# A change to a kernel

A Trainium2 kernel in Tile. Each change is traced through the code before it is run; then its result is given, and at the end why.

## The inputs

From the reference program:

~~~python
D_MODEL = 2048
BATCH = 1
SEQ = 512
DEPTH = 1
MEM_LEN = 256
HEAD_DIM = 128
N_CONV_GROUPS = 4
CONV_W = N_CONV_GROUPS * HEAD_DIM
CONV_K = 31
N_FOX_HEADS = 8
FOX_W = N_FOX_HEADS * HEAD_DIM
N_MEM_HEADS = 4
MEM_W = N_MEM_HEADS * HEAD_DIM
MIX_W = CONV_W + FOX_W + MEM_W
Q_BLOCK = 128
EPS = 1e-6
FORGET_BIAS_INIT = 2.0
SPLITS = (
    CONV_W,
    2 * CONV_W,
    3 * CONV_W,
    3 * CONV_W + FOX_W,
    3 * CONV_W + 2 * FOX_W,
    3 * CONV_W + 3 * FOX_W,
    3 * CONV_W + 3 * FOX_W + N_FOX_HEADS,
    3 * CONV_W + 4 * FOX_W + N_FOX_HEADS,
    3 * CONV_W + 4 * FOX_W + N_FOX_HEADS + MEM_W,
)
D_IN = 3 * CONV_W + 4 * FOX_W + N_FOX_HEADS + 2 * MEM_W
kernel_name = "hybrid_conformer_fox_memory_layer"
_drawn_inputs = setup_inputs
def setup_inputs(seed: int = 0) -> dict:
    key = jax.random.key(seed)
    ks = jax.random.split(key, 16)
    n = jax.random.normal
    f32 = jnp.float32
    return {
        "x": n(ks[0], (BATCH, SEQ, D_MODEL), f32),
        "mem": n(ks[1], (BATCH, MEM_LEN, D_MODEL), f32),
        "norm_g": 1.0 + 0.05 * n(ks[2], (DEPTH, D_MODEL), f32),
        "mem_norm_g": 1.0 + 0.05 * n(ks[3], (DEPTH, D_MODEL), f32),
        "w_in": n(ks[4], (DEPTH, D_MODEL, D_IN), f32) * D_MODEL ** -0.5,
        "b_f": FORGET_BIAS_INIT + 0.1 * n(ks[5], (DEPTH, N_FOX_HEADS), f32),
        "conv_w": n(ks[6], (DEPTH, CONV_K, CONV_W), f32) * CONV_K ** -0.5,
        "conv_b": 0.02 * n(ks[7], (DEPTH, CONV_W), f32),
        "conv_ln_g": 1.0 + 0.05 * n(ks[8], (DEPTH, CONV_W), f32),
        "conv_ln_b": 0.02 * n(ks[9], (DEPTH, CONV_W), f32),
        "w_conv_pw": n(ks[10], (DEPTH, CONV_W, CONV_W), f32) * CONV_W ** -0.5,
        "w_mem_kv": n(ks[11], (DEPTH, D_MODEL, 2 * MEM_W), f32) * D_MODEL ** -0.5,
        "w_out": n(ks[12], (DEPTH, MIX_W, D_MODEL), f32) * MIX_W ** -0.5,
        "final_g": 1.0 + 0.05 * n(ks[13], (D_MODEL,), f32),
    }
def setup_inputs(seed=0):
    import zlib
    import numpy as np
    out = dict(_drawn_inputs(seed))
    spreads = {}
    factors = {'norm_g': 2.746,
     'mem_norm_g': 8.0,
     'b_f': 52.72,
     'conv_b': 7.977,
     'conv_ln_g': 5.575,
     'conv_ln_b': 36.416}
    for name, (base, spread) in spreads.items():
        noise = np.random.default_rng([zlib.crc32(name.encode()), seed]).standard_normal(out[name].shape)
        drawn = base * np.exp(spread * noise) if base else spread * noise
        out[name] = __import__('jax').numpy.asarray(drawn.astype(out[name].dtype))
    for name, factor in factors.items():
        out[name] = (out[name] * factor).astype(out[name].dtype)
    return out
~~~

## The kernel

This version passes the check below.

~~~python
import math
from collections import deque
from contextlib import ExitStack
import concourse.bass as bass
import concourse.tile as tile
from concourse import mybir
from concourse._compat import with_exitstack
from concourse.masks import make_identity
F32 = mybir.dt.float32
F32R = mybir.dt.float32r
BF16 = mybir.dt.bfloat16
AF = mybir.ActivationFunctionType
ALU = mybir.AluOpType
AX = mybir.AxisListType
P = 128
S = 512
D = 2048
KT = D // P
NT = S // P
M = 256
MT = M // P
CW = 512
FW = 1024
MW = 512
NH = 8
NM = 4
TAPS = 31
EPS = 1e-6
SC = P ** -0.5
MASKED = -3.0e38
WARM = 16
PLAIN = 1
C_A, C_B, C_G = 0, CW, 2 * CW
F_Q = 3 * CW
F_K = F_Q + FW
F_V = F_K + FW
F_F = F_V + FW
F_G = F_F + NH
M_Q = F_G + FW
M_G = M_Q + MW
@with_exitstack
def hybrid_layer_kernel(
    ctx: ExitStack,
    tc: tile.TileContext,
    x: bass.AP,
    mem: bass.AP,
    norm_g: bass.AP,
    mem_norm_g: bass.AP,
    w_in: bass.AP,
    b_f: bass.AP,
    conv_w: bass.AP,
    conv_b: bass.AP,
    conv_ln_g: bass.AP,
    conv_ln_b: bass.AP,
    w_conv_pw: bass.AP,
    w_mem_kv: bass.AP,
    w_out: bass.AP,
    final_g: bass.AP,
    out: bass.AP,
):
    nc = tc.nc
    x, mem, out = x[0], mem[0], out[0]
    w_in, w_mem_kv, w_out, w_pw = w_in[0], w_mem_kv[0], w_out[0], w_conv_pw[0]
    const = ctx.enter_context(tc.tile_pool(name="const", bufs=1))
    wp = ctx.enter_context(tc.tile_pool(name="wp", bufs=2))
    dr = ctx.enter_context(tc.tile_pool(name="dr", bufs=1, space=bass.MemoryType.DRAM))
    yd = [dr.tile([P, S], F32, name=f"yd{k}") for k in range(KT)]
    ps_pj = ctx.enter_context(tc.tile_pool(name="ps_pj", bufs=5, space=bass.MemoryType.PSUM))
    ps_at = ctx.enter_context(tc.tile_pool(name="ps_at", bufs=3, space=bass.MemoryType.PSUM))
    uid = [0]
    def nm(s):
        uid[0] += 1
        return f"{s}_{uid[0]}"
    def pj(shape=(P, S)):
        return ps_pj.tile(list(shape), F32, tag="pj", name=nm("pj"))
    def at(shape=(P, S)):
        return ps_at.tile(list(shape), F32, tag="at", name=nm("at"))
    def split(hi, lo, src, scale=None):
        if scale is None:
            nc.scalar.copy(hi, src)
            nc.vector.tensor_tensor(lo, src, hi.bitcast(F32), ALU.subtract)
        else:
            nc.scalar.activation(hi, src, AF.Identity, scale=scale)
            nc.vector.scalar_tensor_tensor(
                lo, src, scale, hi.bitcast(F32), ALU.mult, ALU.subtract
            )
    def mm3(o, a, b, start, stop):
        (ah, al), (bh, bl) = a, b
        nc.tensor.matmul(o, ah, bh, start=start, stop=False)
        nc.tensor.matmul(o, ah, bl, start=False, stop=False)
        nc.tensor.matmul(o, al, bh, start=False, stop=stop)
    bg = deque()
    def background(n):
        for _ in range(min(n, len(bg))):
            bg.popleft()()
    def raw_tile(n, c):
        return wp.tile([P, n, c], F32, tag="raw", name=nm("raw"), bufs=6)
    def operand(src, out=None):
        if out is None:
            out = tuple(
                wp.tile(list(src.shape), F32R, tag=t, name=nm(t), bufs=3) for t in ("whi", "wlo")
            )
        split(*out, src)
        return out
    def weights(src, n, c, raw=None, hold=None):
        half = n // 2
        src = src.rearrange("(k p) f -> p k f", p=P)
        parts = []
        for j in range(2):
            rows = slice(j * half, (j + 1) * half)
            r = raw_tile(half, c) if raw is None else raw[:, rows, :]
            nc.sync.dma_start(out=r, in_=src[:, rows, :])
            parts.append(operand(r, tuple(t[:, rows, :] for t in hold) if hold else None))
        return lambda k: tuple(t[:, k % half, :] for t in parts[k // half])
    ident = const.tile([P, P], F32, name="ident")
    make_identity(nc, ident)
    mean_r = const.tile([P, P], F32R, name="mean_r")
    half_neg = const.tile([P, 1], F32, name="half_neg")
    nc.vector.memset(half_neg, -0.5)
    NROW = 2 * KT + 3 * (CW // P)
    cols = const.tile([P, NROW], F32, name="cols")
    cwt = const.tile([P, CW // P, TAPS], F32, name="cwt")
    bf_t = const.tile([NH, 1], F32, name="bf_t")
    ccol = const.tile([P, NT, NH], F32, name="ccol")
    LO = 32
    c_parts = const.tile([LO + NH, S], F32R, name="c_parts")
    nc.vector.memset(c_parts.bitcast(F32), 0.0)
    sel = const.tile([LO + NH, NH], F32R, name="sel")
    nc.vector.memset(sel.bitcast(F32), 0.0)
    for r in (0, LO):
        nc.vector.tensor_copy(sel[r : r + NH, :], ident[r : r + NH, r : r + NH])
    hpool = ctx.enter_context(ExitStack())
    ht = hpool.enter_context(tc.tile_pool(name="ht", bufs=1, side="right"))
    hs_ = [tuple(ht.tile([P, 2, S], F32R, name=f"h{w}{g}") for w in "hl") for g in range(KT // 2)]
    h_hi = [hs_[k // 2][0][:, k % 2, :] for k in range(KT)]
    h_lo = [hs_[k // 2][1][:, k % 2, :] for k in range(KT)]
    mpool = ctx.enter_context(ExitStack())
    mkv = mpool.enter_context(tc.tile_pool(name="mkv", bufs=1, side="right"))
    mk = [mkv.tile([P, NM, M], F32R, name=f"mk{i}") for i in range(2)]
    mv = [mkv.tile([P, MT, MW], F32R, name=f"mv{i}") for i in range(2)]
    with tc.tile_pool(name="start", bufs=1) as st:
        m_hi = [st.tile([P, M], F32R, name=f"mh{k}") for k in range(KT)]
        m_lo = [st.tile([P, M], F32R, name=f"ml{k}") for k in range(KT)]
        mean_f = st.tile([P, P], F32, name="mean_f")
        nc.vector.memset(mean_f, 1.0 / CW)
        nc.vector.tensor_copy(mean_r, mean_f)
        mgain = st.tile([KT, P], F32, name="mgain")
        nc.sync.dma_start(out=mgain, in_=mem_norm_g[0].rearrange("(k p) -> k p", p=P))
        pt = at((P, P))
        for _ in range(WARM):
            nc.tensor.transpose(pt, ident, ident)
        def load_small():
            small = st.tile([NROW - KT, P], F32, name="small")
            r = 0
            for src in (norm_g[0], conv_b[0], conv_ln_g[0], conv_ln_b[0]):
                k = src.shape[0] // P
                nc.gpsimd.dma_start(out=small[r : r + k, :], in_=src.rearrange("(k p) -> k p", p=P))
                r += k
            cwr = st.tile([TAPS, CW], F32, name="cwr")
            nc.gpsimd.dma_start(out=cwr, in_=conv_w[0])
            nc.gpsimd.dma_start(out=bf_t, in_=b_f.rearrange("o h -> h o"))
            return small, cwr
        mrow = [st.tile([P, D], F32, tag="rows", name=f"mr{t}", bufs=4) for t in range(MT)]
        xrows = []
        def load_x(t):
            xrows.append(st.tile([P, D], F32, tag="rows", name=f"xr{t}", bufs=4))
            nc.sync.dma_start(out=xrows[t], in_=x[t * P : (t + 1) * P, :])
        def sum_squares(rs, xt):
            junk = st.tile([P, D], BF16, tag="junk", name=nm("junk"), bufs=1)
            nc.scalar.activation(junk, xt, AF.Square, accum_out=rs)
        def rstd(rs):
            nc.vector.tensor_scalar(rs, rs, 1.0 / D, EPS, ALU.mult, ALU.add)
            nc.gpsimd.tensor_tensor(
                rs, rs, half_neg[:, 0:1].to_broadcast(list(rs.shape)), ALU.pow
            )
        def norm_x(t):
            rs = st.tile([P, 1], F32, tag="rs", name=nm("rs"), bufs=4)
            sum_squares(rs, xrows[t])
            rstd(rs)
            nc.vector.tensor_scalar(xrows[t], xrows[t], rs, None, ALU.mult)
        QC = D // 4
        os_ = [pj() for _ in range(MT)]
        wvs = []
        for q in range(4):
            qs = slice(q * QC, (q + 1) * QC)
            for t in range(MT):
                nc.sync.dma_start(out=mrow[t][:, qs], in_=mem[t * P : (t + 1) * P, qs])
            raw = None
            if q >= 2:
                raw = st.tile([P, D], F32, tag="rows", name=f"rv{q}", bufs=4)
                raw = raw.rearrange("p (k f) -> p k f", f=MW)
            wvs.append(weights(w_mem_kv[q * QC : (q + 1) * QC, MW : 2 * MW], 4, MW, raw))
            if q == 0:
                small, cwr = load_small()
                pt = at((P, KT))
                nc.tensor.transpose(pt, mgain, ident[:KT, :KT])
                nc.vector.tensor_copy(cols[:, :KT], pt)
            for k in range(4 * q, 4 * q + 4):
                pt = at((P, M))
                for t in range(MT):
                    nc.tensor.transpose(
                        pt[:, t * P : (t + 1) * P], mrow[t][:, k * P : (k + 1) * P], ident
                    )
                split(m_hi[k], m_lo[k], pt, scale=cols[:, k : k + 1])
            for kk in range(4):
                k = 4 * q + kk
                for t in range(MT):
                    sl = slice(t * P, (t + 1) * P)
                    mm3(os_[t], (m_hi[k][:, sl], m_lo[k][:, sl]), wvs[q](kk), k == 0, k == KT - 1)
        rsm = st.tile([P, MT], F32, name="rsm")
        for t in range(MT):
            sum_squares(rsm[:, t : t + 1], mrow[t])
        rstd(rsm)
        diag = st.tile([P, MT, P], F32, name="diag")
        for t in range(MT):
            nc.vector.tensor_scalar(diag[:, t, :], ident, rsm[:, t : t + 1], None, ALU.mult)
            split(mv[0][:, t, :], mv[1][:, t, :], os_[t], scale=rsm[:, t : t + 1])
        ones = st.tile([P, P], F32, name="ones")
        nc.vector.memset(ones, 1.0)
        rbc = st.tile([P, M], F32, name="rbc")
        pt = at((P, NROW - KT))
        nc.tensor.transpose(pt, small, ident[: NROW - KT, : NROW - KT])
        nc.vector.tensor_copy(cols[:, KT:], pt)
        def x_column(k):
            pt = (at, pj)[k % 2]()
            for t in range(NT):
                nc.tensor.transpose(
                    pt[:, t * P : (t + 1) * P], xrows[t][:, k * P : (k + 1) * P], ident
                )
            split(h_hi[k], h_lo[k], pt, scale=cols[:, KT + k : KT + k + 1])
        for h in range(NM):
            wk = weights(w_mem_kv[:, h * P : (h + 1) * P], KT, P)
            load_x(h)
            norm_x(h)
            o = pj((P, M))
            for k in range(KT):
                mm3(o, wk(k), (m_hi[k], m_lo[k]), k == 0, k == KT - 1)
                if h == NM - 1:
                    x_column(k)
            if h == 0:
                pt = at((P, M))
                for t in range(MT):
                    nc.tensor.matmul(
                        pt[:, t * P : (t + 1) * P], ones, diag[:, t, :], start=True, stop=True
                    )
                nc.vector.tensor_copy(rbc, pt)
            kt = st.tile([P, M], F32, tag="kt", name=nm("kt"), bufs=1)
            nc.vector.tensor_tensor(kt, o, rbc, ALU.mult)
            split(mk[0][:, h, :], mk[1][:, h, :], kt)
        pt = at((P, (CW // P) * TAPS))
        for c in range(CW // P):
            nc.tensor.transpose(
                pt[:, c * TAPS : (c + 1) * TAPS], cwr[:, c * P : (c + 1) * P], ident[:TAPS, :TAPS]
            )
        nc.vector.tensor_copy(cwt.rearrange("p c j -> p (c j)"), pt)
    conv_b_c = lambda c: cols[:, 2 * KT + c : 2 * KT + c + 1]
    ln_g_c = lambda c: cols[:, 2 * KT + 4 + c : 2 * KT + 5 + c]
    ln_b_c = lambda c: cols[:, 2 * KT + 8 + c : 2 * KT + 9 + c]
    def project(f0, per=0):
        w = weights(w_in[:, f0 : f0 + P], KT, P)
        o = pj()
        for k in range(KT):
            mm3(o, w(k), (h_hi[k], h_lo[k]), k == 0, k == KT - 1)
        background(per)
        return o
    def silu_of(pool, o, tag, bufs):
        sg = pool.tile([P, S], F32, tag=tag, name=nm(tag), bufs=bufs)
        nc.scalar.activation(sg, o, AF.Sigmoid)
        nc.vector.tensor_tensor(sg, o, sg, ALU.mult)
        return sg
    NC = CW // P
    PAD = TAPS - 1
    with tc.tile_pool(name="conv", bufs=1, reuse_waits="tile") as cp:
        cs = [tuple(cp.tile([P, S], F32R, name=f"cs{w}{c}") for w in "hl") for c in range(NC)]
        acc = [cp.tile([P, S], F32, tag=f"acc{c}", name=f"acc{c}") for c in range(NC)]
        def taps_of(c, up):
            a = acc[c]
            def first():
                nc.vector.tensor_scalar(
                    a, up[:, 0:S], cwt[:, c, 0:1], conv_b_c(c), ALU.mult, ALU.add
                )
            def tap(j):
                return lambda: nc.vector.scalar_tensor_tensor(
                    a, up[:, j : j + S], cwt[:, c, j : j + 1], a, ALU.mult, ALU.add
                )
            bg.append(first)
            bg.extend(tap(j) for j in range(1, TAPS))
        def conv_in(c):
            oa = project(C_A + c * P, 6)
            ob = project(C_B + c * P, 6)
            up = cp.tile([P, PAD + S], F32, tag="up", name=nm("up"), bufs=3)
            nc.gpsimd.memset(up[:, 0:PAD], 0.0)
            sg = cp.tile([P, S], F32, tag="sgb", name=nm("sgb"), bufs=2)
            nc.scalar.activation(sg, ob, AF.Sigmoid)
            nc.vector.tensor_tensor(up[:, PAD:], oa, sg, ALU.mult)
            taps_of(c, up)
        def mem_query(ma, h):
            o = project(M_Q + h * P, 7)
            qh = ma.tile([P, S], F32R, tag="qh", name=nm("qh"), bufs=1)
            ql = ma.tile([P, S], F32R, tag="ql", name=nm("ql"), bufs=1)
            split(qh, ql, o)
            return qh, ql
        def mem_probs(ma, h, q):
            qh, ql = q
            pr = []
            for i2 in range(2):
                sp = at((P, 2, M))
                for j in range(2):
                    sl = slice((2 * i2 + j) * P, (2 * i2 + j + 1) * P)
                    mm3(sp[:, j, :], (qh[:, sl], ql[:, sl]), (mk[0][:, h, :], mk[1][:, h, :]), True, True)
                ng = ma.tile([P, 2], F32, tag="ng", name=nm("ng"), bufs=4)
                nc.vector.tensor_reduce(ng, sp, AX.X, ALU.max, negate=True)
                nc.vector.tensor_scalar(ng, ng, SC, None, ALU.mult)
                pp = ma.tile([P, 2, M], F32, tag="pp", name=nm("pp"), bufs=2)
                sm = ma.tile([P, 2], F32, tag="sm", name=nm("sm"), bufs=4)
                for j in range(2):
                    nc.scalar.activation(
                        pp[:, j, :], sp[:, j, :], AF.Exp,
                        bias=ng[:, j : j + 1], scale=SC, accum_out=sm[:, j : j + 1],
                    )
                nc.vector.reciprocal(sm, sm)
                for j in range(2):
                    nc.vector.tensor_scalar(pp[:, j, :], pp[:, j, :], sm[:, j : j + 1], None, ALU.mult)
                pr.append(pp)
            return pr
        def mem_attend(ma, h, pr, gate):
            pts = []
            for mt in range(MT):
                tp = at()
                for i in range(NT):
                    nc.tensor.transpose(
                        tp[:, i * P : (i + 1) * P], pr[i // 2][:, i % 2, mt * P : (mt + 1) * P], ident
                    )
                th = ma.tile([P, S], F32R, tag="th", name=nm("th"), bufs=2)
                tl = ma.tile([P, S], F32R, tag="tl", name=nm("tl"), bufs=2)
                split(th, tl, tp)
                pts.append((th, tl))
            ov = at()
            for mt in range(MT):
                hs = slice(h * P, (h + 1) * P)
                mm3(ov, (mv[0][:, mt, hs], mv[1][:, mt, hs]), pts[mt], mt == 0, mt == MT - 1)
            nc.vector.tensor_tensor(gate, ov, gate, ALU.mult)
            nc.gpsimd.dma_start(out=yd[12 + h], in_=gate)
        fgs = {}
        def forget_logits(fg):
            wf = fg.tile([P, KT, NH], F32, name="wf")
            nc.gpsimd.dma_start(
                out=wf, in_=w_in[:, F_F : F_F + NH].rearrange("(k p) f -> p k f", p=P)
            )
            wfs = fg.tile([P, KT, P], F32R, name="wfs")
            nc.gpsimd.memset(wfs.bitcast(F32), 0.0)
            split(wfs[:, :, 0:NH], wfs[:, :, NH : 2 * NH], wf)
            fo = pj()
            for k in range(KT):
                nc.tensor.matmul(fo, wfs[:, k, :], h_hi[k], start=k == 0, stop=False)
                nc.tensor.matmul(fo, wfs[:, k, :], h_lo[k], start=False, stop=k == KT - 1)
            f2 = fg.tile([2 * NH, S], F32, name="f2")
            nc.vector.tensor_copy(f2, fo[: 2 * NH, :])
            fl = fg.tile([NH, S], F32, name="fl")
            nc.gpsimd.dma_start(out=fl, in_=f2[NH : 2 * NH, :])
            fgs.update(f2=f2, fl=fl)
        def log_sigmoid(fg):
            z, e = fgs["f2"][:NH, :], fgs["fl"]
            nc.vector.tensor_tensor(z, z, e, ALU.add)
            nc.vector.tensor_scalar(z, z, bf_t, None, ALU.add)
            nc.vector.scalar_tensor_tensor(e, z, -1.0, z, ALU.mult, ALU.max)
            nc.scalar.activation(e, e, AF.Exp, scale=-1.0)
            u = fg.tile([NH, S], F32, name="u")
            nc.vector.tensor_scalar(u, e, 1.0, None, ALU.add)
            lu = fg.tile([NH, S], F32, name="lu")
            nc.scalar.activation(lu, u, AF.Ln)
            nc.vector.scalar_tensor_tensor(e, u, -1.0, e, ALU.add, ALU.subtract)
            nc.vector.reciprocal(u, u)
            nc.vector.tensor_tensor(e, e, u, ALU.mult)
            nc.vector.tensor_tensor(lu, lu, e, ALU.subtract)
            HALF = S // 2
            cs = [fg.tile([NH, HALF + S], F32, name=f"cs{i}") for i in range(2)]
            for t in cs:
                nc.vector.memset(t[:, :HALF], 0.0)
            nc.vector.scalar_tensor_tensor(cs[0][:, HALF:], z, 0.0, lu, ALU.min, ALU.subtract)
            cur, step = 0, 1
            def double(a, b, step):
                return lambda: nc.vector.tensor_tensor(
                    b[:, HALF:], a[:, HALF:], a[:, HALF - step : HALF - step + S], ALU.add
                )
            adds = []
            while step < S:
                adds.append(double(cs[cur], cs[1 - cur], step))
                cur, step = 1 - cur, 2 * step
            c = cs[cur][:, HALF:]
            adds.append(lambda: split(c_parts[:NH], c_parts[LO:], c))
            fgs["c"] = c
            for f in reversed(adds):
                bg.appendleft(f)
        def forget_columns():
            c = fgs["c"]
            pc = at((P, NT * NH))
            for i in range(NT):
                nc.tensor.transpose(
                    pc[:, i * NH : (i + 1) * NH], c[:, i * P : (i + 1) * P], ident[:NH, :NH]
                )
            nc.vector.tensor_copy(ccol.rearrange("p i h -> p (i h)"), pc)
        conv_in(0)
        with tc.tile_pool(name="fg", bufs=1, reuse_waits="tile") as fg:
            forget_logits(fg)
            conv_in(1)
            log_sigmoid(fg)
            conv_in(2)
            forget_columns()
        conv_in(3)
        with tc.tile_pool(name="matt", bufs=1, reuse_waits="tile") as ma:
            gates = []
            def conv_gate(c):
                tag, bufs = ("sgb", 2) if c < 2 else (f"acc{c}", 1)
                gates.append(silu_of(cp, project(C_G + c * P), tag, bufs))
            def spare():
                return cp.tile([P, PAD + S], F32, tag="up", name=nm("up"), bufs=3)[:, :S]
            def over_channels(total):
                hi, lo = cs[0]
                split(hi, lo, total)
                m = pj()
                nc.tensor.matmul(m, mean_r, hi, start=True, stop=False)
                nc.tensor.matmul(m, mean_r, lo, start=False, stop=True)
                return m
            def centre():
                total = spare()
                nc.vector.tensor_tensor(total, acc[0], acc[1], ALU.add)
                for c in range(2, NC):
                    nc.vector.tensor_tensor(total, total, acc[c], ALU.add)
                mu = over_channels(total)
                for c in range(NC):
                    nc.vector.tensor_tensor(acc[c], acc[c], mu, ALU.subtract)
            def normalise():
                total, sq = spare(), spare()
                nc.vector.tensor_tensor(total, acc[0], acc[0], ALU.mult)
                for c in range(1, NC):
                    nc.vector.tensor_tensor(sq, acc[c], acc[c], ALU.mult)
                    nc.vector.tensor_tensor(total, total, sq, ALU.add)
                var = over_channels(total)
                ve, rs = spare(), spare()
                nc.vector.tensor_scalar(ve, var, EPS, None, ALU.add)
                nc.scalar.activation(rs, ve, AF.Ln)
                nc.scalar.activation(rs, rs, AF.Exp, scale=-0.5)
                nc.vector.tensor_tensor(ve, ve, rs, ALU.mult)
                nc.vector.scalar_tensor_tensor(ve, ve, -0.5, rs, ALU.mult, ALU.mult)
                nc.vector.scalar_tensor_tensor(rs, ve, 1.5, rs, ALU.add, ALU.mult)
                for c in range(NC):
                    nc.vector.tensor_tensor(acc[c], acc[c], rs, ALU.mult)
                for c in range(NC):
                    a = acc[c]
                    sg = spare()
                    nc.scalar.activation(sg, a, AF.Sigmoid, bias=ln_b_c(c), scale=ln_g_c(c))
                    nc.vector.tensor_scalar(a, a, ln_g_c(c), ln_b_c(c), ALU.mult, ALU.add)
                    nc.vector.tensor_tensor(a, a, sg, ALU.mult)
                    split(*cs[c], a)
            pending = None
            for h in range(NM):
                q = mem_query(ma, h)
                if pending:
                    mem_attend(ma, *pending)
                if h == NM - 1:
                    background(len(bg))
                    centre()
                gate = silu_of(ma, project(M_G + h * P, 8), "mgate", 2)
                if h == NM - 1:
                    normalise()
                pending = (h, mem_probs(ma, h, q), gate)
            conv_gate(0)
            mem_attend(ma, *pending)
        mpool.close()
        spool = hpool.enter_context(
            tc.tile_pool(name="sums", bufs=1, side="right", reuse_waits="tile")
        )
        sums = [
            [tuple(spool.tile([P, 2, M], F32R, name=f"s{i}{w}{g}") for w in "hl") for g in range(4)]
            for i in range(3)
        ]
        def quarter(g, feature, token):
            sl = slice(token * M, (token + 1) * M)
            return tuple(t[:, :, sl] for t in hs_[g + 4 * feature])
        tpool = ctx.enter_context(ExitStack())
        stmp = tpool.enter_context(tc.tile_pool(name="stmp", bufs=1, reuse_waits="tile"))
        def tmp(tag):
            return stmp.tile([P, 2, M], F32, tag=tag, name=nm(tag), bufs=1)
        def whole(out, parts):
            hi, lo = parts
            nc.vector.tensor_tensor(out, hi.bitcast(F32), lo.bitcast(F32), ALU.add)
        def first_sums(g):
            t1, t2, t3 = tmp("t1"), tmp("t2"), tmp("t3")
            whole(t1, quarter(g, 0, 1))
            whole(t2, quarter(g, 1, 1))
            nc.vector.tensor_tensor(t2, t1, t2, ALU.add)
            split(*sums[0][g], t2)
            whole(t3, quarter(g, 0, 0))
            nc.vector.tensor_tensor(t1, t3, t1, ALU.subtract)
            split(*sums[2][g], t1)
            nc.vector.tensor_tensor(t2, t2, t3, ALU.subtract)
            split(*sums[1][g], t2)
        def last_sum(g, t1, t2):
            whole(t1, quarter(g, 1, 0))
            whole(t2, sums[1][g])
            nc.vector.tensor_tensor(t1, t1, t2, ALU.subtract)
            split(*quarter(g, 0, 1), t1)
        for c in range(1, NC):
            conv_gate(c)
            if c < 3:
                first_sums(2 * c - 2)
                first_sums(2 * c - 1)
        os_ = [pj() for _ in range(NC)]
        wpw = weights(w_pw, NC, CW)
        for k in range(NC):
            wh, wl = wpw(k)
            for c in range(NC):
                cs_ = slice(c * P, (c + 1) * P)
                mm3(os_[c], (wh[:, cs_], wl[:, cs_]), cs[k], k == 0, k == NC - 1)
        for c in range(NC):
            nc.vector.tensor_tensor(gates[c], os_[c], gates[c], ALU.mult)
            nc.gpsimd.dma_start(out=yd[c], in_=gates[c])
        tpool.close()
    with tc.tile_pool(name="fox", bufs=1, reuse_waits="tile") as fx:
        pth = [fx.tile([P, max(S - j * P, M)], F32R, name=f"pth{j}") for j in range(NT)]
        ptl = [fx.tile([P, max(S - j * P, M)], F32R, name=f"ptl{j}") for j in range(NT)]
        nc.vector.memset(pth[NT - 1][:, 0:P].bitcast(F32), 0.0)
        nc.vector.memset(ptl[NT - 1][:, 0:P].bitcast(F32), 0.0)
        a11 = [quarter(g, 0, 0) for g in range(4)]
        a12 = [quarter(g, 1, 0) for g in range(4)]
        a22 = [quarter(g, 1, 1) for g in range(4)]
        s4 = [quarter(g, 0, 1) for g in range(4)]
        s1, s2, s3 = sums
        def plus(o, p, q):
            with tc.high_priority():
                nc.vector.tensor_tensor(o, p, q, ALU.add)
        def less(o, p, q):
            nc.vector.tensor_tensor(o, p, q, ALU.subtract)
        def kept(src, tag):
            t = fx.tile([P, M], F32, tag=tag, name=nm(tag), bufs=2)
            with tc.high_priority():
                nc.scalar.copy(t, src)
            return t
        def pair(fa, fb):
            HK = KT // 2
            def load(f0, half):
                r = raw_tile(HK, P)
                rows = slice(half * HK * P, (half + 1) * HK * P)
                nc.sync.dma_start(
                    out=r, in_=w_in[rows, f0 : f0 + P].rearrange("(k p) f -> p k f", p=P)
                )
                return r
            def product(o, w, a, start=False):
                wh, wl = operand(w)
                for k in range(HK):
                    ah, al = (t[:, k % 2, :] for t in a[k // 2])
                    for i, (p, q) in enumerate(((wh, ah), (wh, al), (wl, ah))):
                        nc.tensor.matmul(
                            o, p[:, k, :], q, start=start and k == 0 and i == 0,
                            stop=k == HK - 1 and i == 2, skip_group_check=True,
                        )
            b11, b12, b22, b21 = load(fa, 0), load(fb, 0), load(fb, 1), load(fa, 1)
            x1, zo, x2 = (pj((P, M)) for _ in range(3))
            product(x1, b11, a11, start=True)
            yield
            p1 = kept(x1, "p1")
            less(b11, b12, b11)
            product(zo, b11, s1, start=True)
            p5 = kept(zo, "p5")
            less(b11, b22, b11)
            product(x2, b11, s2, start=True)
            plus(x2, x2, p1)
            u2 = kept(x2, "u2")
            product(x1, b21, a12)
            product(zo, b22, s4)
            less(b12, b22, b12)
            product(x2, b12, s3)
            col = fx.tile([P, S], F32, tag="col", name=nm("col"), bufs=2)
            plus(col[:, M:], x2, p5)
            plus(col[:, :M], zo, u2)
            less(b21, b21, b11)
            yield
            product(x2, b21, a22)
            yield (x1, x2), col
        def parts(tag):
            return tuple(fx.tile([P, S], F32R, tag=tag + w, name=nm(tag)) for w in "hl")
        def halves(t):
            return [t[:, :M], t[:, M:]]
        def queries_keys(xs, col):
            q, k = parts("fq"), parts("fk")
            split(*k, col)
            for x_, hi, lo in zip(xs, halves(q[0]), halves(q[1])):
                split(hi, lo, x_)
            return q, k
        def gate_values(xs, col):
            gate = fx.tile([P, S], F32, tag="fgate", name=nm("fgate"), bufs=2)
            for x_, g in zip(xs, halves(gate)):
                nc.scalar.activation(g, x_, AF.Sigmoid)
                nc.vector.tensor_tensor(g, x_, g, ALU.mult)
            vp = at()
            for j in range(NT):
                sl = slice(j * P, (j + 1) * P)
                nc.tensor.transpose(vp[:, sl], col[:, sl], ident)
            v = tuple(fx.tile([P, NT, P], F32R, tag=t, name=nm(t)) for t in ("vh", "vl"))
            split(*v, vp.rearrange("p (j d) -> p j d", d=P))
            return gate, v
        def probs(h, q, k):
            cb = at()
            nc.tensor.matmul(cb, sel[:, h : h + 1].to_broadcast([LO + NH, P]), c_parts, start=True, stop=True)
            res = []
            for i in range(NT):
                n = (i + 1) * P
                sl = slice(i * P, n)
                b = fx.tile([P, n], F32, tag=f"b{i}", name=nm("b"))
                nc.scalar.activation(b, cb[:, :n], AF.Identity, scale=-1.0, bias=ccol[:, i, h : h + 1])
                nc.gpsimd.affine_select(
                    out=b[:, sl], in_=b[:, sl], pattern=[[-1, P]], compare_op=ALU.is_ge,
                    fill=MASKED, base=0, channel_multiplier=1,
                )
                w = max(n, M)
                sp = at((P, w))
                mm3(sp, (q[0][:, sl], q[1][:, sl]), (k[0][:, :w], k[1][:, :w]), True, True)
                nc.vector.scalar_tensor_tensor(b, sp[:, :n], SC, b, ALU.mult, ALU.add)
                ng = fx.tile([P, 1], F32, tag="ng", name=nm("ng"), bufs=4)
                nc.vector.tensor_reduce(ng, b, AX.X, ALU.max, negate=True)
                sm = fx.tile([P, 1], F32, tag="sm", name=nm("sm"), bufs=4)
                nc.scalar.activation(b, b, AF.Exp, bias=ng, accum_out=sm)
                nc.vector.reciprocal(sm, sm)
                nc.vector.tensor_scalar(b, b, sm, None, ALU.mult)
                res.append(b)
            return res
        def attend(h, v, pr, gate):
            vh, vl = v
            ov = at()
            for j in range(NT):
                n = S - j * P
                tp = at((P, n))
                for i in range(j, NT):
                    nc.tensor.transpose(
                        tp[:, (i - j) * P : (i - j + 1) * P], pr[i][:, j * P : (j + 1) * P], ident
                    )
                w = max(n, M)
                split(pth[j][:, w - n :], ptl[j][:, w - n :], tp)
            for j in range(NT):
                w = max(S - j * P, M)
                mm3(
                    ov[:, S - w :], (vh[:, j, :], vl[:, j, :]), (pth[j], ptl[j]),
                    j == 0, j == NT - 1,
                )
            nc.vector.tensor_tensor(gate, ov, gate, ALU.mult)
            nc.gpsimd.dma_start(out=yd[4 + h], in_=gate)
        pr = {}
        def after_qk(h):
            return lambda xs, col: pr.update({h: probs(h, *queries_keys(xs, col))})
        def after_gv(h):
            def f(xs, col):
                gate, v = gate_values(xs, col)
                attend(h, v, pr.pop(h), gate)
            return f
        def plain_pair(fa, fb):
            oa, ob = project(fa), project(fb)
            yield
            col = fx.tile([P, S], F32, tag="col", name=nm("col"), bufs=2)
            nc.scalar.copy(col, ob)
            yield
            yield halves(oa), col
        work = []
        for h in range(NH):
            work.append((F_Q + h * P, F_K + h * P, after_qk(h)))
            work.append((F_G + h * P, F_V + h * P, after_gv(h)))
        before = None
        for i, (fa, fb, then) in enumerate(work + [(None, None, None)]):
            if fa is not None:
                steps = (plain_pair if i < PLAIN else pair)(fa, fb)
                next(steps)
            if i == PLAIN - 1:
                for g in range(4):
                    t1, t2 = (
                        fx.tile([P, 2, M], F32, tag="col", name=nm("t"), bufs=2) for _ in range(2)
                    )
                    last_sum(g, t1, t2)
            if before:
                before[1](*next(before[0]))
            if fa is not None:
                next(steps)
                before = (steps, then)
    hpool.close()
    with tc.tile_pool(name="outp", bufs=1, side="right", reuse_waits="tile") as op:
        order = [0, 1, 2, 3, 12, 13, 14, 15, 4, 5, 6, 7, 8, 9, 10, 11]
        ys = {}
        def parts_of(ks):
            for k in ks:
                ys[k] = tuple(op.tile([P, S], F32R, name=f"y{w}{k}") for w in "hl")
        parts_of(order[:8])
        res = [op.tile([P, D], F32, name=f"res{t}") for t in range(NT)]
        first = True
        for k in order:
            yf = op.tile([P, S], F32, tag="yf", name=nm("yf"), bufs=8)
            if k == order[8]:
                parts_of(order[8:])
            nc.sync.dma_start(out=yf, in_=yd[k])
            split(*ys[k], yf)
        gb = op.tile([P, D], F32, name="gb")
        def residual():
            for t in range(NT):
                nc.sync.dma_start(out=res[t], in_=x[t * P : (t + 1) * P, :])
            nc.sync.dma_start(out=gb, in_=final_g[None, :].to_broadcast([P, D]))
        sst = [op.tile([P, 5], F32, name=f"sst{t}") for t in range(NT)]
        NB = D // S
        for n in range(NB):
            cs_ = slice(n * S, (n + 1) * S)
            final = n == NB - 1
            os_ = [pj() for _ in range(NT)] if n % 2 == 0 else [pj()] + [at() for _ in range(NT - 1)]
            def chunk(q, hold=None):
                k0 = order[4 * q]
                return weights(w_out[k0 * P : (k0 + 4) * P, cs_], 4, S, hold=hold)
            def product(t, q, kk, w):
                yh, yl = ys[order[4 * q] + kk]
                sl = slice(t * P, (t + 1) * P)
                mm3(os_[t], (yh[:, sl], yl[:, sl]), w(kk), q == 0 and kk == 0, q == 3 and kk == 3)
            for q in range(2 if final else 4):
                w = chunk(q)
                for kk in range(4):
                    for t in range(NT):
                        product(t, q, kk, w)
                if n == 0 and q == 1:
                    residual()
            if final:
                held = [op.tile([P, 4, S], F32R, name=nm("held")) for _ in range(2)]
                ws = [chunk(2), chunk(3, held)]
            for t in range(NT):
                if final:
                    for q in (2, 3):
                        for kk in range(4):
                            product(t, q, kk, ws[q - 2])
                rt = res[t][:, cs_]
                nc.vector.tensor_tensor(rt, rt, os_[t], ALU.add)
                junk = op.tile([P, S], F32, tag="junk2", name=nm("junk2"), bufs=2)
                nc.scalar.activation(junk, rt, AF.Square, accum_out=sst[t][:, n : n + 1])
                if not final:
                    nc.vector.tensor_tensor(rt, rt, gb[:, cs_], ALU.mult)
                    if n == NB - 2:
                        nc.vector.tensor_reduce(sst[t][:, NB : NB + 1], sst[t][:, : NB - 1], AX.X, ALU.add)
                        nc.vector.tensor_scalar(
                            sst[t][:, NB : NB + 1], sst[t][:, NB : NB + 1], EPS * D, None, ALU.add
                        )
                    continue
                rs = op.tile([P, 1], F32, tag="frs", name=nm("frs"), bufs=4)
                nc.vector.tensor_scalar(
                    rs, sst[t][:, n : n + 1], sst[t][:, NB : NB + 1], 1.0 / D, ALU.add, ALU.mult
                )
                nc.gpsimd.tensor_tensor(rs, rs, half_neg, ALU.pow)
                nc.vector.tensor_tensor(rt, rt, gb[:, cs_], ALU.mult)
                for part in range(NB):
                    ps = slice(part * S, (part + 1) * S)
                    if part % 2 == 0:
                        nc.vector.tensor_scalar(res[t][:, ps], res[t][:, ps], rs, None, ALU.mult)
                    else:
                        nc.scalar.activation(res[t][:, ps], res[t][:, ps], AF.Copy, scale=rs)
                    nc.sync.dma_start(out=out[t * P : (t + 1) * P, ps], in_=res[t][:, ps])
_INS = [
    'x', 'mem', 'norm_g', 'mem_norm_g', 'w_in', 'b_f', 'conv_w', 'conv_b', 'conv_ln_g',
    'conv_ln_b', 'w_conv_pw', 'w_mem_kv', 'w_out', 'final_g',
]
_OUTS = [((1, S, D), 'float32')]
def kernel(**inputs):
    import numpy as _np
    import concourse.bacc as _bacc
    import concourse.tile as _tile
    from concourse import mybir as _mybir
    from concourse.bass_utils import run_bass_kernel_spmd as _run
    nc = _bacc.Bacc("TRN2", target_bir_lowering=False, num_devices=1)
    arrays, args = {}, []
    for name in _INS:
        a = _np.ascontiguousarray(inputs[name])
        arrays[f"in_{name}_dram"] = a
        args.append(nc.dram_tensor(f"in_{name}_dram", a.shape, _mybir.dt.from_np(a.dtype), kind="ExternalInput").ap())
    for i, (shape, dtype) in enumerate(_OUTS):
        dt = _mybir.dt.from_np(_np.dtype(dtype))
        args.append(nc.dram_tensor(f"out_{i}_dram", shape, dt, kind="ExternalOutput").ap())
    with _tile.TileContext(nc, schedule_with_timeline_sim=True) as tc:
        hybrid_layer_kernel(tc, *args)
    r = _run(nc, [arrays], core_ids=[0])
    return r.results[0]["out_0_dram"]
~~~

## The check

Each version is built for the chip and then run in the instruction-level simulator with its race detector on. The run must end, and the outputs must be finite and agree with the reference within bounds. A version can fail by a data race, a semaphore race, a deadlock, NaN or inf, wrong values, a read of memory that it has not written, or a refusal by the build. The simulator fills memory that was never written with NaN and refuses most reads of bytes that still belong to an earlier tile. Tile gives a tile its slot at its first write; tiles of one tag take their slots in the order in which the code first writes them, while other ready work may be reordered; a deadlock over slots is found when the kernel is built.

## Change 1, to the kernel above

~~~diff
--- before.py
+++ after.py
@@ -129,9 +129,11 @@
     nc.vector.memset(sel.bitcast(F32), 0.0)
     for r in (0, LO):
         nc.vector.tensor_copy(sel[r : r + NH, :], ident[r : r + NH, r : r + NH])
-    hpool = ctx.enter_context(ExitStack())
-    ht = hpool.enter_context(tc.tile_pool(name="ht", bufs=1, side="right"))
-    hs_ = [tuple(ht.tile([P, 2, S], F32R, name=f"h{w}{g}") for w in "hl") for g in range(KT // 2)]
+    ht = ctx.enter_context(tc.tile_pool(name="ht", bufs=1, side="right", reuse_waits="tile"))
+    hs_ = [
+        tuple(ht.tile([P, 2, S], F32R, tag=f"h{w}{g}", name=f"h{w}{g}") for w in "hl")
+        for g in range(KT // 2)
+    ]
     h_hi = [hs_[k // 2][0][:, k % 2, :] for k in range(KT)]
     h_lo = [hs_[k // 2][1][:, k % 2, :] for k in range(KT)]
     mpool = ctx.enter_context(ExitStack())
@@ -468,11 +470,11 @@
             conv_gate(0)
             mem_attend(ma, *pending)
         mpool.close()
-        spool = hpool.enter_context(
+        spool = ctx.enter_context(
             tc.tile_pool(name="sums", bufs=1, side="right", reuse_waits="tile")
         )
         sums = [
-            [tuple(spool.tile([P, 2, M], F32R, name=f"s{i}{w}{g}") for w in "hl") for g in range(4)]
+            [tuple(spool.tile([P, 2, M], F32R, tag=f"s{i}{w}{g}", name=f"s{i}{w}{g}") for w in "hl") for g in range(4)]
             for i in range(3)
         ]
         def quarter(g, feature, token):
@@ -517,6 +519,43 @@
             nc.vector.tensor_tensor(gates[c], os_[c], gates[c], ALU.mult)
             nc.gpsimd.dma_start(out=yd[c], in_=gates[c])
         tpool.close()
+    order = [0, 1, 2, 3, 12, 13, 14, 15, 4, 5, 6, 7, 8, 9, 10, 11]
+    NB = D // S
+    ys = {}
+    ahead = deque()
+    chunks = deque((n, q) for n in range(NB) for q in range(4))
+    def queued(dst, src):
+        tc.keep_in_program_order(nc.sync.dma_start(out=dst, in_=src))
+    def room_h(w, g):
+        return ht.tile([P, 2, S], F32R, tag=f"h{w}{g}", name=nm("rh"))
+    def room_s(i, w, g, dt=F32R):
+        return spool.tile([P, S], dt, tag=f"s{i}{w}{g}", name=nm("rs"))
+    def y_parts(k):
+        i = order.index(k)
+        if i < 8:
+            ys[k] = tuple(room_s(1 + i // 4, w, i % 4) for w in "hl")
+        else:
+            t = room_h("hl"[i % 2], (i - 8) // 2)
+            ys[k] = (t[:, 0, :], t[:, 1, :])
+        return ys[k]
+    def load_ys(ks):
+        for i, k in enumerate(ks):
+            yf = room_s(0, "hl"[i % 2], i % 8 // 2, F32)
+            queued(yf, yd[k])
+            split(*y_parts(k), yf)
+    def load_chunk():
+        if not chunks:
+            return
+        n, q = chunks.popleft()
+        for j in range(2):
+            r = raw_tile(2, S)
+            k0 = order[4 * q] + 2 * j
+            src = w_out[k0 * P : (k0 + 2) * P, n * S : (n + 1) * S]
+            queued(r, src.rearrange("(k p) f -> p k f", p=P))
+            ahead.append(r)
+    def chunk(hold=(None, None)):
+        parts = [operand(ahead.popleft(), hold[j]) for j in range(2)]
+        return lambda k: tuple(t[:, k % 2, :] for t in parts[k // 2])
     with tc.tile_pool(name="fox", bufs=1, reuse_waits="tile") as fx:
         pth = [fx.tile([P, max(S - j * P, M)], F32R, name=f"pth{j}") for j in range(NT)]
         ptl = [fx.tile([P, max(S - j * P, M)], F32R, name=f"ptl{j}") for j in range(NT)]
@@ -644,7 +683,10 @@
                     j == 0, j == NT - 1,
                 )
             nc.vector.tensor_tensor(gate, ov, gate, ALU.mult)
-            nc.gpsimd.dma_start(out=yd[4 + h], in_=gate)
+            if h < NH - 1:
+                nc.gpsimd.dma_start(out=yd[4 + h], in_=gate)
+            else:
+                split(*y_parts(4 + h), gate)
         pr = {}
         def after_qk(h):
             return lambda xs, col: pr.update({h: probs(h, *queries_keys(xs, col))})
@@ -675,85 +717,90 @@
                         fx.tile([P, 2, M], F32, tag="col", name=nm("t"), bufs=2) for _ in range(2)
                     )
                     last_sum(g, t1, t2)
+            else_ = fa is None
+            if else_:
+                load_chunk()
+                load_ys(order[:8])
+                load_chunk()
+                load_chunk()
+                load_ys(order[8:15])
             if before:
                 before[1](*next(before[0]))
             if fa is not None:
                 next(steps)
                 before = (steps, then)
-    hpool.close()
-    with tc.tile_pool(name="outp", bufs=1, side="right", reuse_waits="tile") as op:
-        order = [0, 1, 2, 3, 12, 13, 14, 15, 4, 5, 6, 7, 8, 9, 10, 11]
-        ys = {}
-        def parts_of(ks):
-            for k in ks:
-                ys[k] = tuple(op.tile([P, S], F32R, name=f"y{w}{k}") for w in "hl")
-        parts_of(order[:8])
-        res = [op.tile([P, D], F32, name=f"res{t}") for t in range(NT)]
-        first = True
-        for k in order:
-            yf = op.tile([P, S], F32, tag="yf", name=nm("yf"), bufs=8)
-            if k == order[8]:
-                parts_of(order[8:])
-            nc.sync.dma_start(out=yf, in_=yd[k])
-            split(*ys[k], yf)
-        gb = op.tile([P, D], F32, name="gb")
-        def residual():
-            for t in range(NT):
-                nc.sync.dma_start(out=res[t], in_=x[t * P : (t + 1) * P, :])
-            nc.sync.dma_start(out=gb, in_=final_g[None, :].to_broadcast([P, D]))
+    with tc.tile_pool(name="outp", bufs=1, reuse_waits="tile") as op:
         sst = [op.tile([P, 5], F32, name=f"sst{t}") for t in range(NT)]
-        NB = D // S
+        rss = [op.tile([P, 1], F32, name=f"rs{t}") for t in range(NT)]
+        junks = [op.tile([P, S], F32, name=f"junk{i}") for i in range(2)]
+        res = [op.tile([P, NB, S], F32, name=f"res{t}") for t in range(NT - 1)]
+        wide = [
+            [ht.tile([P, 2, S], F32, tag=f"h{w}{g}", name=nm("wide")) for w in "hl"] for g in (4, 5)
+        ]
+        def res_(t, n):
+            return res[t][:, n, :] if t < NT - 1 else wide[0][n // 2][:, n % 2, :]
+        def gain(n):
+            return wide[1][n // 2][:, n % 2, :]
+        def load_residual(t):
+            if t < NT - 1:
+                queued(res[t].rearrange("p n f -> p (n f)"), x[t * P : (t + 1) * P, :])
+                return
+            for j in range(2):
+                sl = slice(2 * j * S, 2 * (j + 1) * S)
+                if t < NT:
+                    src = x[t * P : (t + 1) * P, sl]
+                else:
+                    src = final_g[None, sl].to_broadcast([P, 2 * S])
+                queued(wide[t - NT + 1][j].rearrange("p n f -> p (n f)"), src)
+        later = deque(range(NT + 1))
         for n in range(NB):
-            cs_ = slice(n * S, (n + 1) * S)
             final = n == NB - 1
             os_ = [pj() for _ in range(NT)] if n % 2 == 0 else [pj()] + [at() for _ in range(NT - 1)]
-            def chunk(q, hold=None):
-                k0 = order[4 * q]
-                return weights(w_out[k0 * P : (k0 + 4) * P, cs_], 4, S, hold=hold)
             def product(t, q, kk, w):
                 yh, yl = ys[order[4 * q] + kk]
                 sl = slice(t * P, (t + 1) * P)
                 mm3(os_[t], (yh[:, sl], yl[:, sl]), w(kk), q == 0 and kk == 0, q == 3 and kk == 3)
             for q in range(2 if final else 4):
-                w = chunk(q)
+                w = chunk()
+                load_chunk()
+                if later:
+                    load_residual(later.popleft())
                 for kk in range(4):
                     for t in range(NT):
                         product(t, q, kk, w)
-                if n == 0 and q == 1:
-                    residual()
             if final:
-                held = [op.tile([P, 4, S], F32R, name=nm("held")) for _ in range(2)]
-                ws = [chunk(2), chunk(3, held)]
+                ws = [chunk(), chunk([(room_h("h", g), room_h("l", g)) for g in (6, 7)])]
             for t in range(NT):
                 if final:
                     for q in (2, 3):
                         for kk in range(4):
                             product(t, q, kk, ws[q - 2])
-                rt = res[t][:, cs_]
+                rt = res_(t, n)
                 nc.vector.tensor_tensor(rt, rt, os_[t], ALU.add)
-                junk = op.tile([P, S], F32, tag="junk2", name=nm("junk2"), bufs=2)
+                junk = junks[t % 2]
                 nc.scalar.activation(junk, rt, AF.Square, accum_out=sst[t][:, n : n + 1])
                 if not final:
-                    nc.vector.tensor_tensor(rt, rt, gb[:, cs_], ALU.mult)
+                    nc.vector.tensor_tensor(rt, rt, gain(n), ALU.mult)
                     if n == NB - 2:
                         nc.vector.tensor_reduce(sst[t][:, NB : NB + 1], sst[t][:, : NB - 1], AX.X, ALU.add)
                         nc.vector.tensor_scalar(
                             sst[t][:, NB : NB + 1], sst[t][:, NB : NB + 1], EPS * D, None, ALU.add
                         )
                     continue
-                rs = op.tile([P, 1], F32, tag="frs", name=nm("frs"), bufs=4)
+                rs = rss[t]
                 nc.vector.tensor_scalar(
                     rs, sst[t][:, n : n + 1], sst[t][:, NB : NB + 1], 1.0 / D, ALU.add, ALU.mult
                 )
                 nc.gpsimd.tensor_tensor(rs, rs, half_neg, ALU.pow)
-                nc.vector.tensor_tensor(rt, rt, gb[:, cs_], ALU.mult)
+                nc.vector.tensor_tensor(rt, rt, gain(n), ALU.mult)
                 for part in range(NB):
                     ps = slice(part * S, (part + 1) * S)
+                    rp = res_(t, part)
                     if part % 2 == 0:
-                        nc.vector.tensor_scalar(res[t][:, ps], res[t][:, ps], rs, None, ALU.mult)
+                        nc.vector.tensor_scalar(rp, rp, rs, None, ALU.mult)
                     else:
-                        nc.scalar.activation(res[t][:, ps], res[t][:, ps], AF.Copy, scale=rs)
-                    nc.sync.dma_start(out=out[t * P : (t + 1) * P, ps], in_=res[t][:, ps])
+                        nc.scalar.activation(rp, rp, AF.Copy, scale=rs)
+                    nc.sync.dma_start(out=out[t * P : (t + 1) * P, ps], in_=rp)
 _INS = [
     'x', 'mem', 'norm_g', 'mem_norm_g', 'w_in', 'b_f', 'conv_w', 'conv_b', 'conv_ln_g',
     'conv_ln_b', 'w_conv_pw', 'w_mem_kv', 'w_out', 'final_g',
~~~

### Trace

1. The hunks, in order.
   - Hunk 1: `ht` moves onto `ctx`, gets `reuse_waits="tile"`, and its 16 tiles get tags `hh0`..`hl7` (bufs 1, [P, 2, S], 4 KiB per partition).
   - Hunk 2: `sums` moves onto `ctx`; its 24 tiles get tags `s{i}{w}{g}` (2 KiB each).
   - Hunk 3: helpers `queued`, `room_h`, `room_s`, `y_parts`, `load_ys`, `load_chunk`, `chunk`, with queues `ahead` and `chunks`.
   - Hunk 4: the last head splits `gate` directly into y parts, with no trip through `yd[11]`.
   - Hunk 5: the extra trip of the work loop prefetches weight chunks and ys. The output section puts `res`, `junks`, `rss` in `outp`, and puts the last residual row and the gain in `wide` (tags of h4, l4, h5, l5). `load_residual` runs once per chunk from `later`.

2. Pool order. On the right side `ht` is opened first, then `mkv`, which `mpool.close()` ends, and then `sums`. Both surviving pools stay open until `ctx` unwinds. `spool` is entered inside the conv block but on `ctx`, so it outlives that block, and `room_s` finds it. This closes on `spool = ctx.enter_context(`. The output pool now opens on the left after `fox` has gone. It holds three residual rows of 8 KiB, two junk tiles of 2 KiB and small columns, less than the removed pool held, so no space sum is needed.

3. Which y goes where? In `y_parts`, i = 0..3 takes `room_s(1, w, i)`, i = 4..7 takes `room_s(2, w, i-4)`. i = 8 takes h0, 9 takes l0, 14 takes h3 and 15 takes l3. No tag is taken twice. [P, S] has the same bytes as [P, 2, M].
   Are the old owners finished? s2 and s3 are last read by `product(x2, b11, s2)` and `product(x2, b12, s3)`. `hs_[0..3]` serve `a11` and `s4`, last read by `product(zo, b22, s4)`. All of these precede the second `yield` of the last pair, reached at i = 15. The only product left is `product(x2, b21, a22)`, which reads `hs_[4..7]`. None of the y slots overlaps it.

4. The yf staging. The first `load_ys` writes eight tiles tagged s0 (h and l, g 0..3), formerly `s1`, whose last read `product(zo, b11, s1)` is past. The second call takes seven again, each after the split of its predecessor. `order[8:15]` is 4..10. `yd[10]` is written by head 6's attend, which runs at i = 14, before these loads at i = 16. Head 7 is k = 11, index 15, filled by `split(*y_parts(4 + h), gate)` when `before[1]` runs. All sixteen entries of `ys` therefore exist.

5. Raw slots. The tag has six. The last pair holds b11, b12, b22, b21. Three `load_chunk` calls write six raw tiles: the first two fit beside the pair, the next three follow b11, b12, b22, and the sixth follows b21. The reader of b21 is `operand(w)` in the pending product, traced afterwards.
   Could this be a slot cycle? That split runs on ScalarE and VectorE and needs only b21 and a whi/wlo slot, none of which depends on a queued load. The loads behind the sixth tile on the sync queue do wait, and their splits stand earlier in the text than b21's. Ready work may be reordered, though, so b21's split can be placed first. What `tc.keep_in_program_order` constrains beyond the DMA it is given is not printed. On the printed lines no cycle is forced.

6. Chunk counts. `chunks` has 16 entries. Three are prefetched, so `ahead` holds six tiles. Each trip pops two and loads two. The loop makes 4 + 4 + 4 + 2 = 14 trips; the thirteenth loads the last entry and the fourteenth returns at `if not chunks`. Two chunks then remain for `ws`, four tiles, matching the two `chunk` calls. The rows agree: `k0 = order[4 * q] + 2 * j` with `k % 2` and `k // 2` gives kk = 0..3 in order. The held pair goes to h6, l6, h7, l7, shape [P, 2, S], equal to the raw tile, with old readers traced already.

7. The residual rows. Are `res_(t, n)` and `gain(n)` written before they are read? `later = deque(range(NT + 1))` holds 0, 1, 2, 3, 4. One is popped per trip of `for q in range(2 if final else 4)`.
   - n = 0, q = 0: `load_residual(0)`, res0.
   - n = 0, q = 1: `load_residual(1)`, res1.
   - n = 0, q = 2: `load_residual(2)`, res2.
   - n = 0, q = 3: `load_residual(3)`, where t = NT - 1 and `t < NT`, so x rows 384..511 go into `wide[0]`.
   - n = 1, q = 0: `load_residual(4)`, `final_g` into `wide[1]`.

   All four residual rows are traced before the t loop of n = 0. The gain is not.

8. The t loop of n = 0. With t = 0, `nc.vector.tensor_tensor(rt, rt, os_[t], ALU.add)` reads res0, which is written. Then, as n = 0 is not final, `nc.vector.tensor_tensor(rt, rt, gain(n), ALU.mult)` runs. `gain(0)` is `wide[1][0][:, 0, :]`, the new tile of tag hh5. Its only writer is the DMA of `load_residual(4)`, traced in the next trip of n.
   Does any other line write that tile? `wide[1]` is written only in `load_residual`, and nothing else calls that function. The old `residual()`, which loaded `gb` with the rows at n = 0, q = 1, is removed. So four reads of the gain (t = 0..3) precede its first write.

9. Can scheduling save it? Dependencies follow the traced order: a read before a write is a write-after-read, so the later DMA is held behind the multiply instead of feeding it. A tile also receives its slot only at its first write, so at this read the new hh5 tile has no slot, and the bytes were last those of `hs_[5]`'s high part. The fault is on every schedule. For n = 1, 2, 3 the gain has been loaded, so only column block 0 of the output would be touched.

10. Remaining places, briefly. In the final trip `rss[t]` is written before the power, and `junks[t % 2]` is rewritten after its own ScalarE write, with the order tracked. `res_(3, part)` covers parts 0..3 in `wide[0]`. The operand kinds on each engine are unchanged: no GpSimd operand is in PSUM, which the Trainium skill forbids.

11. Weighing. The slot order in step 5 is only a possibility resting on an unprinted helper. The gain read in step 8 is certain: five loads are dealt over four trips, and the fifth item is needed after the fourth. The forecast is a read of a tile before anything has written it, refused as unwritten or foreign bytes, with a cyclic wait at build time as the lesser alternative.

Verdict before the run: it reads memory that it has not written, or goes out of bounds (chance of passing: 3 in 100).

### Result

The version read memory that it had not written, or went out of bounds.

~~~text
RuntimeError: Attempt to read data for sbuf tensor wide_1046_7454 (id: 967) accessed memory that's potentially conflicting with
  - hh5_116 (line 134, id: 25)
~~~

## Trying a fix

Steps 7 to 9 found this: wide_1046_7454 (id 967) is the gain half that `gain(0)` reads, and hh5_116 (id 25, line 134) is the earlier hh5 tile of `hs_`. The fifth load must be traced before the n = 0 epilogue.

~~~diff
--- before.py
+++ after.py
@@ -764,5 +764,5 @@
                 w = chunk()
                 load_chunk()
-                if later:
+                for _ in range(min(len(later), 1 + q // 3)):
                     load_residual(later.popleft())
                 for kk in range(4):
~~~

The trips of n = 0 now deal 1 + 1 + 1 + 2 = 5 loads, so x rows 384 to 511 and the gain both precede the epilogue; later trips find `later` empty. No tile is added. The gain DMA moves ahead of one chunk load, and its old hh5 readers all come earlier, so no cycle follows. What remains is a fault that the stopped run hid, in the later blocks or the held tiles. Chance of passing: 89 in 100.

The patched version passed the check.

The run confirms that tracing the fifth load before the n = 0 epilogue removes the refused read, and that no later block or held tile hid a second fault in the check; the patched version was not run on a chip. The patch cures the fault, since the gain is now written before `gain(0)` reads it. It gives up only the spacing of one residual load per trip: the gain's two DMAs now stand before the chunk load of n = 1, q = 0. The prefetch and the reused slots stay.

## Why change 1 failed

Tile takes its dependencies from the order in which the code traces the accesses, so a load traced after its reader waits for that reader and cannot feed it. Before the change, `residual()` ran at n = 0, q = 1 and loaded `gb` together with the rows, ahead of the first t loop.

A chip would be harmed too: the multiply would take whatever bytes lie there instead of the gain, in output columns 0 to 511 (not run).

The trace in hindsight. Steps 7 and 8 decided it, and step 9's reading of whose bytes lay under the gain agrees with the message.

Step 2's "so no space sum is needed" does not follow from the smaller output pool alone, because `ht` and `sums` now stay open beside it; the build of the patched version shows that they fit.

The patched version keeps the prefetch of step 5 in the same order, so its pass settles that doubt for the build. Step 5 rested on the unprinted `keep_in_program_order`.

To carry over. When loads are dealt out one per loop trip, count the trips before the first reader against the position of the load it needs, especially where the new tile reuses an older tile's slot.
